# A change to a kernel

A Trainium2 kernel in raw Bass. Each change is traced through the code before it is run; then its result is given, and at the end why.

## The inputs

From the reference program:

~~~python
D_MODEL = 2048
BATCH = 1
SEQ = 256
DEPTH = 2
N_MIXERS = 2
RMS_EPS = 1e-6
LN_EPS = 1e-5
CONV_WIDTH = 31
DA_HEADS = 8
DA_HEAD_DIM = D_MODEL // (2 * DA_HEADS)
DA_V_DIM = 2 * DA_HEAD_DIM
ROPE_THETA = 500000.0
ROT_DIM = DA_HEAD_DIM // 4
Q_BLOCK = 128
D_FF = 5504
FFN_CONV_WIDTH = 3
N_CONF = (DEPTH + 1) // 2
N_ATTN = DEPTH // 2
kernel_name = "hybrid_conformer_diffattn_convffn"
_drawn_inputs = setup_inputs
def setup_inputs(seed: int = 0) -> dict:
    key = jax.random.key(seed)
    ks = jax.random.split(key, 32)
    f32 = jnp.float32
    D, F = D_MODEL, D_FF
    def nrm(k, shape, scale):
        return jax.random.normal(k, shape, f32) * scale
    x = jax.random.normal(ks[0], (BATCH, SEQ, D), f32)
    positions = jnp.broadcast_to(jnp.arange(SEQ, dtype=jnp.int32)[None, :], (BATCH, SEQ))
    return {
        "x": x,
        "positions": positions,
        "norm_mix": 1.0 + nrm(ks[1], (DEPTH, D), 0.01),
        "norm_ffn": 1.0 + nrm(ks[2], (DEPTH, D), 0.01),
        "norm_final": 1.0 + nrm(ks[3], (D,), 0.01),
        "conv_w_in": nrm(ks[4], (N_CONF, D, 2 * D), D ** -0.5),
        "conv_b_in": nrm(ks[5], (N_CONF, 2 * D), 0.01),
        "conv_dw": nrm(ks[6], (N_CONF, CONV_WIDTH, D), CONV_WIDTH ** -0.5),
        "conv_dw_b": nrm(ks[7], (N_CONF, D), 0.01),
        "conv_ln_g": 1.0 + nrm(ks[8], (N_CONF, D), 0.01),
        "conv_ln_b": nrm(ks[9], (N_CONF, D), 0.01),
        "conv_w_out": nrm(ks[10], (N_CONF, D, D), D ** -0.5),
        "conv_b_out": nrm(ks[11], (N_CONF, D), 0.01),
        "attn_w_qkv": nrm(ks[12], (N_ATTN, D, 2 * DA_HEADS * DA_HEAD_DIM * 2 + DA_HEADS * DA_V_DIM), D ** -0.5),
        "attn_lq1": nrm(ks[13], (N_ATTN, DA_HEAD_DIM), 0.1),
        "attn_lk1": nrm(ks[14], (N_ATTN, DA_HEAD_DIM), 0.1),
        "attn_lq2": nrm(ks[15], (N_ATTN, DA_HEAD_DIM), 0.1),
        "attn_lk2": nrm(ks[16], (N_ATTN, DA_HEAD_DIM), 0.1),
        "attn_subln_g": 1.0 + nrm(ks[17], (N_ATTN, DA_V_DIM), 0.01),
        "attn_w_o": nrm(ks[18], (N_ATTN, DA_HEADS * DA_V_DIM, D), (DA_HEADS * DA_V_DIM) ** -0.5),
        "ffn_w_gate": nrm(ks[19], (DEPTH, D, F), D ** -0.5),
        "ffn_w_up": nrm(ks[20], (DEPTH, D, F), D ** -0.5),
        "ffn_dw": nrm(ks[21], (DEPTH, FFN_CONV_WIDTH, F), FFN_CONV_WIDTH ** -0.5),
        "ffn_dw_b": nrm(ks[22], (DEPTH, F), 0.01),
        "ffn_w_down": nrm(ks[23], (DEPTH, F, D), F ** -0.5),
    }
def setup_inputs(seed=0):
    import zlib
    import numpy as np
    out = dict(_drawn_inputs(seed))
    spreads = {}
    factors = {'norm_mix': 5.653,
     'norm_ffn': 6.009,
     'norm_final': 34.613,
     'conv_b_in': 5.719,
     'conv_ln_g': 5.95,
     'conv_ln_b': 5.543,
     'conv_b_out': 9.286,
     'attn_lq1': 64.0,
     'attn_lk1': 51.52,
     'attn_subln_g': 64.0,
     'ffn_dw_b': 8.0,
     'conv_dw_b': 6.0,
     'attn_lq2': 5.556,
     'attn_lk2': 6.058}
    for name, (base, spread) in spreads.items():
        noise = np.random.default_rng([zlib.crc32(name.encode()), seed]).standard_normal(out[name].shape)
        drawn = base * np.exp(spread * noise) if base else spread * noise
        out[name] = __import__('jax').numpy.asarray(drawn.astype(out[name].dtype))
    for name, factor in factors.items():
        out[name] = (out[name] * factor).astype(out[name].dtype)
    return out
~~~

## The kernel

This version passes the check below. Parts that the changes do not touch are left out, as marked.

~~~python
from contextlib import ExitStack
import numpy as np
import concourse.bass as bass
from concourse import mybir
P = 128
F32 = mybir.dt.float32
F32R = mybir.dt.float32r
I32 = mybir.dt.int32
ALU = mybir.AluOpType
ACT = mybir.ActivationFunctionType
AX = mybir.AxisListType
HEADS = 8
# ... lines 13 to 16 left out
X_PARTS = 4
STAGES = 4
PIECES = 4
BANKS = 4
BLOCK_TILES = 16
# ... lines 22 to 36 left out
    forward, inverse, kernel = [np.ones(n)], [np.ones(n) / n], [np.ones(n)]
# ... lines 38 to 46 left out
    forward, inverse, kernel = (np.array(m) for m in (forward, inverse, kernel))
# ... lines 48 to 50 left out
        part = slice(h * m, (h + 1) * m)
# ... lines 52 to 60 left out
        self.engine, self.sem, self.base, self.i, self.per, self.k = engine, sem, 0, 0, 0, 0
# ... lines 62 to 73 left out
    def wait(self, k=None):
        self.engine.wait_ge(self.sem, self.value(self.k if k is None else k))
def trunk(nc, x_in, positions, norm_mix, norm_ffn, norm_final, conv_w_in, conv_b_in, conv_dw, conv_dw_b,
          conv_ln_g, conv_ln_b, conv_w_out, conv_b_out, attn_w_qkv, attn_lq1, attn_lk1, attn_lq2, attn_lk2,
          attn_subln_g, attn_w_o, ffn_w_gate, ffn_w_up, ffn_dw, ffn_dw_b, ffn_w_down, rope_rows, dft_rows, out):
    _, T, D = x_in.shape
# ... lines 80 to 83 left out
    KD, KF, TB = D // P, F // P, T // P
# ... lines 85 to 90 left out
    WIDE = 4 * P
    KB = BLOCK_TILES // 4
    CH = D // WIDE
    ND = (KF + KB - 1) // KB
    NB = {"conv_in": KD // KB, "conv_out": KD // KB, "down0": ND, "v": KD // KB, "wo": KD // KB, "down1": ND}
    B, C = {}, {}
    blocks = units = 0
    for name, nb, ncks in [("conv_in", 2 * CH * KD // KB, 2 * CH * TB), ("conv_out", CH * KD // KB, CH * TB), ("up0", 2 * KF, 2 * KF),
                           ("down0", CH * ND, CH * TB), ("qk", 2 * KD, 2 * KD), ("v", CH * KD // KB, CH * TB),
                           ("wo", CH * KD // KB, CH * TB), ("up1", 2 * KF, 2 * KF), ("down1", CH * ND, CH * TB)]:
        B[name], C[name] = blocks, units
        blocks, units = blocks + nb, units + ncks
    BLOCKS = blocks
    ORDER = {name: [(c, j) for c in range(2 * CH if name == "conv_in" else CH) for j in range(NB[name])] for name in NB}
# ... lines 105 to 108 left out
    ENDS = {name: {ORDER[name].index((c, NB[name] - 1)): c for c in range(CH)} for name in NB}
    SHORT = {B[name] + ND * c + ND - 1 for name in ("down0", "down1") for c in range(CH)}
    def depth(n):
        return KF - KB * (ND - 1) if n in SHORT else KB
# ... lines 113 to 118 stand in the diff
    GATE = {"up0": 0, "up1": KF}
    BATCH = 1
# ... lines 121 to 125 left out
    STAT = {name: n for n, name in enumerate(["input", "conv_out", "down0", "wo", "down1"])}
    with ExitStack() as ctx:
        def sb(name, shape, dt=F32, stack=ctx):
            return stack.enter_context(nc.sbuf_tensor("sb_" + name, shape, dt))
        def sem(name):
            return ctx.enter_context(nc.semaphore(name))
        sb("lead", [P, 224])
        stage = sb("stage", [P, STAGES, BLOCK_TILES * P])
        w_hi = sb("w_hi", [P, PIECES, BLOCK_TILES // 2 * P], F32R)
        w_lo = sb("w_lo", [P, PIECES, BLOCK_TILES // 2 * P], F32R)
        resid = sb("resid", [P, TB, D])
# ... lines 137 to 140 left out
        normed = sb("normed", [P, KD, 2 * T], F32R)
        ident = sb("ident", [P, P])
        ones = sb("ones", [P, P])
        mask = sb("mask", [P, 3, P])
# ... lines 145 to 148 left out
        row_scale = sb("row_scale", [P, len(STAT), TB])
# ... lines 150 to 155 left out
        par_d = sb("par_d", [P, 4 * KD])
# ... lines 157 to 169 left out
        conv_mem = ExitStack()
        conv_op = sb("conv_op", [P, KD, 2 * T], F32R, stack=conv_mem)
        conv_mem.close()
        conv_mem = ExitStack()
        glu_op = sb("glu_op", [P, TB, 2, WIDE], F32R, stack=conv_mem)
        prod_op = sb("prod_op", [P, TB, 2, 2, WIDE], F32R, stack=conv_mem)
        prod = sb("prod", [P, TB * 2, WIDE], stack=conv_mem)
        in_rows = sb("in_rows", [P, 2, 2, WIDE], stack=conv_mem)
        tap_rows = sb("tap_rows", [P, 2, D], stack=conv_mem)
        dft_hi = sb("dft_hi", [P, 6, P], F32R, stack=conv_mem)
        dft_lo = sb("dft_lo", [P, 6, P], F32R, stack=conv_mem)
        conv = sb("conv", [P, TB, D], stack=conv_mem)
        rows_c = sb("rows_c", [2 * KD + 2, P], stack=conv_mem)
        rows_f = sb("rows_f", [2 * KF, FTAPS + 1, P], stack=conv_mem)
        pos_i = sb("pos_i", [ROT, T], I32, stack=conv_mem)
        turns_2pi = sb("turns_2pi", [ROT, T], stack=conv_mem)
        conv_mem.close()
        start_mem = ExitStack()
        lam_rows = sb("lam_rows", [P, 4, P], stack=start_mem)
# ... lines 189 to 195 stand in the diff
        kern_op = sb("kern_op", [STACK, 2, P], F32R, stack=start_mem)
        sb("before_conv", [P, 2 * TB * 2 * WIDE + TB * 2 * WIDE + 2 * 2 * WIDE + 2 * D + 2 * 6 * P
                           - 8 * P - D - 2 * P], stack=start_mem)
        taps_op = sb("taps_op", [STACK, D], F32R, stack=start_mem)
# ... lines 200 to 221 left out
        attn_mem.close()
# ... lines 223 to 229 stand in the diff
            sem, ["par_d_loaded", "par_c_loaded", "par_f_loaded", "rope_loaded", "lam_loaded", "stored"])
        hi_ready, lo_ready, pieces_done = map(sem, ["hi_ready", "lo_ready", "pieces_done"])
        evacuated = sem("evacuated")
        corr_ready = sem("corr_ready")
        gate_ready, gate_acted = sem("gate_ready"), sem("gate_acted")
        value_ready, operand_hi, operand_ready = map(sem, ["value_ready", "operand_hi", "operand_ready"])
        squared, sq_ready, root_ready, diag_row_ready, stat_ready, rms_ready = map(
            sem, ["squared", "sq_ready", "root_ready", "diag_row_ready", "stat_ready", "rms_ready"])
        resid_turned = sem("resid_turned")
        bias_loaded, gain_loaded, gained, const_ready = map(sem, ["bias_loaded", "gain_loaded", "gained", "const_ready"])
        consts_ready = sem("consts_ready")
        par_turned, par_kept = sem("par_turned"), sem("par_kept")
# ... lines 242 to 246 left out
        gate_opened, glu_ready, glu_high, glu_split, forward_done = map(
            sem, ["gate_opened", "glu_ready", "glu_high", "glu_split", "forward_done"])
        prod_ready, prod_high, prod_split, inverse_done, conv_kept = map(
            sem, ["prod_ready", "prod_high", "prod_split", "inverse_done", "conv_kept"])
        ln_ready, ln_rooted, ln_scaled, ln_turned, ln_silu = map(
            sem, ["ln_ready", "ln_rooted", "ln_scaled", "ln_turned", "ln_silu"])
        qk_ready, scored, biased, exped, prob_ready, prob_turned, prob_kept = map(
            sem, ["qk_ready", "scored", "biased", "exped", "prob_ready", "prob_turned", "prob_kept"])
        o_ready, o_squared, o_summed, o_stat, o_root, o_normed = map(
            sem, ["o_ready", "o_squared", "o_summed", "o_stat", "o_root", "o_normed"])
# ... lines 257 to 262 stand in the diff
            return w.rearrange("(k p) (c n) -> p k c n", p=P, n=P)
# ... lines 264 to 266 left out
        w_in_r = rows_of(conv_w_in[0])
# ... lines 268 to 274 left out
        def _(sp):
# ... lines 276 to 298 left out
            def conv_in_block(at):
                c, j = ORDER["conv_in"][at]
                first = WIDE * (c // 2) + (0 if c % 2 else D)
                if at >= STAGES:
                    sp.wait_ge(lo_ready, 2 * (at - STAGES) + 2)
# ... lines 304 to 310 stand in the diff
                cols = slice(WIDE * c, WIDE * (c + 1))
                for n, v in enumerate((conv_b_in[0:1, D:2 * D], conv_b_in[0:1, 0:D])):
                    sp.dma_start(in_rows[:, c % 2, n, :], v[:, cols].to_broadcast([P, WIDE])
                                 ).then_inc(in_rows_loaded, 16)
            def load_dw_bias(c):
                if c == 0:
                    sp.wait_ge(prod_cleared, 1)
                else:
                    sp.wait_ge(prod_split, 4 * c)
# ... lines 320 to 330 stand in the diff
            sp.dma_start(rows_t[:, :], conv_dw).then_inc(taps_loaded, 16)
            load_in_rows(0)
            for at in range(STAGES + 1, 2 * STAGES):
                conv_in_block(at)
            load_in_rows(1)
            for v, at in ((conv_ln_g, 0), (conv_ln_b, KD), (attn_subln_g, 2 * KD)):
                v = v[0].rearrange("(c p) -> c p", p=P)
                sp.dma_start(rows_c[at:at + v.shape[0], :], v).then_inc(par_c_loaded, 16)
            for n, v in enumerate((attn_lq1, attn_lq2, attn_lk1, attn_lk2)):
                sp.dma_start(lam_rows[:, n, :], v[0:1, :].to_broadcast([P, P])).then_inc(lam_loaded, 16)
# ... lines 341 to 366 left out
            def load_gain():
                sp.wait_ge(pieces_done, 2 * B["down1"])
                sp.dma_start(gain_rows[:, :], norm_final.rearrange("(b d) -> b d", b=1).to_broadcast([P, D])
# ... lines 370 to 388 stand in the diff
                                        channel_multiplier=1).then_inc(consts_ready, 1)
# ... lines 390 to 413 left out
            nc.gpsimd.tensor_scalar(quot[:, :], ang[:, :], -1.0, None, ALU.mult).then_inc(angle_ready, 1)
# ... lines 415 to 424 stand in the diff
                nc.scalar.activation(warm[:, at:at + 1], const[:, 0:1], func)
# ... lines 426 to 439 stand in the diff
                                     ACT.Copy).then_inc(corr_ready, 1)
            def operand(i, dst, src, scale, oper):
                nc.scalar.activation(dst, src, ACT.Copy, scale=scale).then_inc(operand_hi, 1)
            def squares(n, c, unit0):
                for b in range(TB):
                    act.wait_ge(evacuated, BANKS + unit0 + TB * c + b + 1)
                    act.wait_ge(squared, TB * (CH * n + c) + b)
                    nc.scalar.activation(square[:, :], resid[:, b, WIDE * c:WIDE * (c + 1)], ACT.Square,
                                         accum_out=sq_parts[:, n, b, c:c + 1]).then_inc(squared, 1)
            def rms_root(n):
# ... lines 450 to 457 stand in the diff
                for b in range(TB):
                    if q or b:
                        act.wait_ge(squared, TB * q + b)
                    nc.scalar.activation(square[:, :], resid[:, b, WIDE * q:WIDE * (q + 1)], ACT.Square,
# ... lines 462 to 466 left out
            def glu_hi(c):
                for b in range(TB):
                    act.wait_ge(glu_ready, TB * c + b + 1)
                    if c:
                        act.wait_ge(forward_done, 4 * (c - 1) + 2 * b + 2)
# ... lines 472 to 478 stand in the diff
                        act.wait_ge(dw_bias_loaded, 16 * TB * (c + 1))
                    nc.scalar.activation(prod_op[0:ROWS, b, m, 0, :], prod[0:ROWS, 2 * b + m, :], ACT.Copy).then_inc(prod_high, 1)
            def keep_conv(c, b, banks):
                act.wait_ge(inverse_done, TB * c + b + 1)
                if (c, b) == (CH - 1, TB - 1):
                    act.wait_ge(conv_measured, TB * CH)
                nc.scalar.activation(conv[:, b, WIDE * c:WIDE * (c + 1)], banks[:, b, :], ACT.Copy).then_inc(conv_kept, 1)
            def taps_hi():
                act.wait_ge(taps_loaded, 16)
                act.wait_ge(dft_loaded, 16)
                nc.scalar.activation(kern_op[:, :, :], dft_in[0:STACK, 6:8, :], ACT.Copy).then_inc(taps_high, 1)
                nc.scalar.activation(taps_op[:, :], rows_t[:, :], ACT.Copy).then_inc(taps_high, 1)
            def keep_taps(n):
                act.wait_ge(taps_turned, n + 1)
                nc.scalar.activation(tap_rows[0:HALF, n % 2, WIDE * (n // 2):WIDE * (n // 2 + 1)],
                                     aux[0:HALF, n % BANKS, :], ACT.Copy).then_inc(taps_kept, 1)
# ... lines 495 to 502 stand in the diff
            x_hi(1)
            for at in range(len(ORDER["conv_in"]) - 1):
                c, j = divmod(at, 8)
                hi(0, (0, at + 2), 0)
# ... lines 507 to 509 left out
                if at == X_PARTS:
                    taps_hi()
# ... lines 512 to 520 stand in the diff
                if at == 7:
                    act.wait_ge(dft_loaded, 16)
                    nc.scalar.activation(dft_hi[:, :, :], dft_in[:, 0:6, :], ACT.Copy).then_inc(dft_high, 1)
# ... lines 524 to 533 left out
                if at == 15:
                    act.wait_ge(angle_abs, 1)
                    nc.scalar.activation(cos_t[:, :], cos_t[:, :], ACT.Sin, bias=const[0:ROT, 2:3],
                                         scale=-1.0).then_inc(angle_acted, 1)
# ... lines 538 to 546 stand in the diff
            warm_up(ACT.Sqrt)
# ... lines 548 to 692 left out
            for b in range(TB):
                act.wait_ge(evacuated, BANKS + C["down1"] + TB * (CH - 1) + b + 1)
# ... lines 695 to 698 left out
                nc.scalar.activation(row_scale[:, n, b:b + 1], sq_sum[:, n, b:b + 1], ACT.Sqrt, bias=const[:, 0:1],
                                     scale=1.0 / D).then_inc(root_ready, 1)
                if b == 0:
                    act.wait_ge(rms_ready, len(STAT))
# ... lines 703 to 708 stand in the diff
            def lo(i, n, h):
                per, first = n
                size, off = columns(first)[h], h * columns(first)[0]
                dve.wait_ge(hi_ready, 2 * per * i + 2 * first + h + 1)
                slot = (2 * first + h) % PIECES
                nc.vector.tensor_tensor(w_lo[:, slot, 0:size], stage[:, first % STAGES, off:off + size],
                                        w_hi[:, slot, 0:size].bitcast(F32), ALU.subtract).then_inc(lo_ready, 1)
# ... lines 716 to 744 left out
            nc.vector.memset(const[:, 2:3], float(np.pi / 2)).then_inc(const_ready, 1)
# ... lines 746 to 755 stand in the diff
                dve.wait_ge(pieces_done, 2 * (8 * c + 4))
                for b in range(TB):
                    nc.vector.scalar_tensor_tensor(out=gate_t[b], in0=acc[:, b, :], scalar=row_scale[:, 0, b:b + 1],
# ... lines 759 to 775 stand in the diff
                                        ALU.subtract).then_inc(glu_split, 1)
# ... lines 777 to 798 left out
            def taps_lo():
                dve.wait_ge(taps_high, 2)
                nc.vector.tensor_tensor(kern_op[64:STACK, :, :], dft_in[64:STACK, 6:8, :],
                                        kern_op[64:STACK, :, :].bitcast(F32), ALU.subtract).then_inc(taps_ready, 1)
                nc.vector.tensor_tensor(taps_op[32:64, :], rows_t[32:64, :], taps_op[32:64, :].bitcast(F32),
                                        ALU.subtract).then_inc(taps_ready, 1)
            def norm_split(k):
                dve.wait_ge(operand_hi, OPER["norm"] + k + 1)
# ... lines 807 to 814 stand in the diff
            x_lo(1)
            for at in range(len(ORDER["conv_in"]) - 1):
                c, j = divmod(at, 8)
# ... lines 818 to 828 left out
                    prod_lo(c - 1, j - 3)
# ... lines 830 to 836 stand in the diff
                    nc.vector.memset(prod[:, :, :], 0.0).then_inc(prod_cleared, 1)
                if at == 7:
                    dve.wait_ge(dft_high, 1)
                    nc.vector.tensor_tensor(dft_lo[:, :, :], dft_in[:, 0:6, :], dft_hi[:, :, :].bitcast(F32),
# ... lines 841 to 846 stand in the diff
                                                    aux[:, 0, k * 2 * KF:(k + 1) * 2 * KF
                                                        ].rearrange("p (l f) -> p l f", l=2))
                    ins.then_inc(par_kept, 1)
# ... lines 850 to 855 stand in the diff
                    own.wait()
# ... lines 857 to 865 left out
            last = CH - 1
# ... lines 867 to 1133 left out
            last = KD // 4 - 1
# ... lines 1135 to 1144 left out
            project("wo", 3, ahead=3)
            up("up1", 1, "wo")
# ... lines 1147 to 1153 stand in the diff
            def last_scale(b):
                dve.wait_ge(squared, TB * (CH * n + CH - 1) + b + 1)
                nc.vector.tensor_reduce(sq_sum[:, n, b:b + 1], sq_parts[:, n, b, :], AX.X, ALU.add).then_inc(sq_ready, 1)
                dve.wait_ge(root_ready, n + b + 1)
                nc.vector.reciprocal(row_scale[:, n, b:b + 1], row_scale[:, n, b:b + 1]).then_inc(rms_ready, 1)
            def last_tail(b):
                dve.wait_ge(rms_ready, n + b + 1)
                cols = resid[:, b, D - WIDE:D]
                nc.vector.scalar_tensor_tensor(out=cols, in0=cols, scalar=row_scale[:, n, b:b + 1],
                                               in1=gain_rows[:, D - WIDE:D], op0=ALU.mult,
# ... lines 1164 to 1175 stand in the diff
        def _(pe):
            def block_mm(i, blocks_per_turn, block_n, chunk_n, operand, arrivals=(), halfway=None):
                bank = chunk_n % BANKS
                pe.wait_ge(evacuated, 4 * i + chunk_n + 1)
                k = 0
                for h in range(2):
                    pe.wait_ge(lo_ready, 2 * blocks_per_turn * i + 2 * block_n + h + 1)
                    slot = (2 * block_n + h) % PIECES
                    if h == 1 and halfway:
                        halfway()
                    for q in range(0, KD // 2, 2):
# ... lines 1187 to 1191 left out
                        for p in (q, q + 1):
                            ins = low_product(bank, slot, p, operand, k + p, k + p == KD - 1)
# ... lines 1194 to 1201 left out
            def wide_block(name, at, operand, tiles, arrivals=(), halfway=None, between=None):
                c, j = ORDER[name][at]
                first = C[name] + TB * c
                n = B[name] + at
# ... lines 1206 to 1217 stand in the diff
                            if tile == k:
                                pe.wait_ge(operand_ready, count)
                        wide = slice(WIDE * q, WIDE * (q + 1))
                        for b in range(TB):
                            bank = (first + b) % BANKS
                            high, low = operand[:, k, b * P:(b + 1) * P], operand[:, k, T + b * P:T + (b + 1) * P]
                            nc.tensor.matmul(acc[:, bank, :], high, w_hi[:, slot, wide], start=k == 0, stop=False)
                            nc.tensor.matmul(acc[:, bank, :], high, w_lo[:, slot, wide], start=False, stop=False)
# ... lines 1226 to 1246 stand in the diff
                if c > 0:
                    pe.wait_ge(operand_ready, OPER[name] + 4 * c)
                for f in range(4):
                    k = 4 * c + f
                    for b in range(TB):
                        ins = nc.tensor.transpose(aux[:, f, b * P:(b + 1) * P], resid[:, b, k * P:(k + 1) * P],
                                                  ident[:, :])
                    ins.then_inc(resid_turned, 1)
# ... lines 1255 to 1262 stand in the diff
            def stat(n):
                pe.wait_ge(diag_row_ready, TB * n)
                for b in range(TB):
                    ins = nc.tensor.matmul(aux[:, 3, T + b * P:T + (b + 1) * P], ones[:, :], diag_row[:, b, :],
                                           start=True, stop=True)
                ins.then_inc(stat_ready, 1)
            def turn_rows(bank, at, src, rows):
                return nc.tensor.transpose(aux[:, bank, at:at + rows], src, ident[0:rows, 0:rows])
# ... lines 1271 to 1281 stand in the diff
                        ins = nc.tensor.transpose(aux[:, k % BANKS, b * P:(b + 1) * P], resid[:, b, k * P:(k + 1) * P],
                                                  ident[:, :])
                    ins.then_inc(x_turned, 1)
            def turn_taps(n):
                if n == 0:
                    pe.wait_ge(taps_ready, 2)
                    pe.wait_ge(operand_ready, OPER["x"] + KD)
                if n >= BANKS:
                    pe.wait_ge(taps_kept, n + 1 - BANKS)
                nc.tensor.matmul(aux[0:HALF, n % BANKS, :], kern_op[:, n % 2, 0:HALF],
                                 taps_op[:, WIDE * (n // 2):WIDE * (n // 2 + 1)], start=True, stop=True
# ... lines 1293 to 1299 stand in the diff
                    ins = turn_rows(0, k * 2 * KF, rows_f[:, k, :], 2 * KF)
                ins.then_inc(par_turned, 1)
            def triple(out, stationary, moving, begin, end):
                (s_hi, s_lo), (m_hi, m_lo) = stationary, moving
# ... lines 1304 to 1316 stand in the diff
                               (glu_op[:, b, 0, :], glu_op[:, b, 1, :]), True, True).then_inc(forward_done, 1)
            def inverse(c, banks):
                for b in range(TB):
                    for source in range(b + 1):
                        for m in range(2):
                            at = 2 + 2 * (b - source) + m
                            pe.wait_ge(prod_split, 4 * c + 2 * source + m + 1)
# ... lines 1324 to 1334 stand in the diff
                    turn_x(at + 1)
# ... lines 1336 to 1354 stand in the diff
                pe.wait_ge(ln_ready, b + 1)
                keep_clock(aux[:, 3, 0:P], 4)
            def turn_norm(q):
                pe.wait_ge(ln_scaled, TB * (q + 1))
                for k in range(4 * q, 4 * q + 4):
                    if q:
                        pe.wait_ge(ln_silu, k + 1 - BANKS)
                    for b in range(TB):
                        ins = nc.tensor.transpose(aux[:, k % BANKS, b * P:(b + 1) * P], conv[:, b, k * P:(k + 1) * P],
# ... lines 1364 to 1500 left out
~~~

## The check

Each version is built for the chip and then run in the instruction-level simulator with its race detector on. The run must end, and the outputs must be finite and agree with the reference within bounds. A version can fail by a data race, a semaphore race, a deadlock, NaN or inf, wrong values, a read of memory that it has not written, or a refusal by the build. The simulator fills memory that was never written with NaN and refuses most reads of bytes that still belong to an earlier tile. The race detector takes semaphore waits and drains, with what follows from them, as order. Queue order serves between TensorE's matmuls and transposes, except in the row-tile case below; on another engine it does not order a compute instruction's write after an earlier compute instruction's read, whatever the distance. It also counts as data races, when nothing orders them, two engines on one PSUM bank and 32-partition quadrant, reads included; two matmuls from different row tiles of one tiling mode into one bank and quadrant; and two Pool instructions in which different Q7 cores both read or both write the same 16 partitions, the cores being counted from each operand's start partition. A wait on an engine's compute instruction covers its earlier compute instructions. Most reads of SBUF or PSUM bytes last written under another tensor's name are refused, padding included.

## Change 1, to the kernel above

~~~diff
--- before.py
+++ after.py
@@ -113,6 +113,7 @@
     def columns(n):
         return [WIDE * min(KB // 2, depth(n) - h) for h in (0, KB // 2)]
     CONSTS = 6
+    TAP_TURNS = {6: (0, 1), 7: (2, 3, 4), 8: (5, 6, 7)}
     CORR, n = {}, 0
     for name, count in [("up0", 2 * KF), ("qk", 2 * KD), ("v", 0), ("up1", 2 * KF)]:
         CORR[name], n = n, n + count
@@ -189,7 +190,7 @@
         lam_prod = sb("lam_prod", [P, 2, P], stack=start_mem)
         lam_sum = sb("lam_sum", [P, 8], stack=start_mem)
         lam_exp = sb("lam_exp", [P, 8], stack=start_mem)
-        rows_d = sb("rows_d", [4 * KD, P], stack=start_mem)
+        rows_d = sb("rows_d", [2 * KD, 2, P], stack=start_mem)
         sb("before_prod_op", [P, TB * 2 * WIDE - 7 * P - 16], stack=start_mem)
         dft_in = sb("dft_in", [P, 8, P], stack=start_mem)
         rows_t = sb("rows_t", [STACK, D], stack=start_mem)
@@ -223,7 +224,9 @@
         hidden = sb("hidden", [P, KF, 2 * T], F32R)
         acc = ctx.enter_context(nc.psum_tensor("acc", [P, BANKS, 2 * T], F32))
         aux = ctx.enter_context(nc.psum_tensor("aux", [P, 4, 2 * T], F32))
-        first_landed = sem("first_landed")
+        tile_landed = [sem(f"tile_landed{q}") for q in range(2)]
+        x_first, first_hi, first_lo, rows_done, source_done = map(
+            sem, ["x_first", "first_hi", "first_lo", "rows_done", "source_done"])
         landed = [sem(f"landed{s}") for s in range(STAGES)]
         x_loaded = [sem(f"x_loaded{h}") for h in range(X_PARTS)]
         par_d_loaded, par_c_loaded, par_f_loaded, rope_loaded, lam_loaded, stored = map(
@@ -257,6 +260,7 @@
         angle_ready, angle_abs, angle_acted, lam_summed, lam_exped = map(
             sem, ["angle_ready", "angle_abs", "angle_acted", "lam_summed", "lam_exped"])
         row_scaled = [sem(f"row_scaled{b}") for b in range(TB)]
+        third_scaled = sem("third_scaled")
         tail_scaled = [sem(f"tail_scaled{b}") for b in range(TB)]
         dve_step, pool_step = sem("dve_step"), sem("pool_step")
         def tiled(w):
@@ -304,7 +308,8 @@
                 dst = stage[:, at % STAGES, :].rearrange("p (k n) -> p k n", n=WIDE)
                 at_half = KB // 2 if at == 0 else 0
                 if at_half:
-                    sp.dma_start(dst[:, 0:at_half, :], w_in_r[:, 0:at_half, first:first + WIDE]).then_inc(first_landed, 16)
+                    sp.dma_start(dst[:, 0, :], w_in_r[:, 0, first:first + WIDE]).then_inc(tile_landed[0], 16)
+                    load_x(2 * P, D // X_PARTS).then_inc(x_loaded[0], 16)
                 sp.dma_start(dst[:, at_half:KB, :], w_in_r[:, KB * j + at_half:KB * (j + 1), first:first + WIDE]
                              ).then_inc(landed[at % STAGES], 16)
             def load_in_rows(c):
@@ -320,11 +325,13 @@
                 for b in range(TB):
                     sp.dma_start(prod[HALF:ROWS, 2 * b, :], conv_dw_b[0:1, WIDE * c:WIDE * (c + 1)]
                                  ).then_inc(dw_bias_loaded, 16)
+            def load_x(begin, end):
+                return sp.dma_start(resid[:, :, begin:end], x_in[0].rearrange("(b p) d -> p b d", p=P)[:, :, begin:end])
             width = D // X_PARTS
-            for h in range(X_PARTS):
-                sp.dma_start(resid[:, :, h * width:(h + 1) * width],
-                             x_in[0].rearrange("(b p) d -> p b d", p=P)[:, :, h * width:(h + 1) * width]
-                             ).then_inc(x_loaded[h], 16)
+            load_x(0, 2 * P).then_inc(x_first, 16)
+            conv_in_block(0)
+            for h in range(1, X_PARTS):
+                load_x(h * width, (h + 1) * width).then_inc(x_loaded[h], 16)
                 conv_in_block(h)
             conv_in_block(STAGES)
             sp.dma_start(dft_in[:, :, :], dft_rows).then_inc(dft_loaded, 16)
@@ -370,19 +377,22 @@
                              ).then_inc(gain_loaded, 16)
             wide("down1", down_r[1], load_gain)
             out_v = out[0].rearrange("(b p) d -> b p d", p=P)
-            for b, scaled_rows, cols in ((0, tail_scaled, slice(D - WIDE, D)), (0, row_scaled, slice(0, D - WIDE)),
-                                         (1, row_scaled, slice(0, D - WIDE)), (1, tail_scaled, slice(D - WIDE, D))):
-                sp.wait_ge(scaled_rows[b], 1)
+            pieces = ((0, tail_scaled[0], slice(D - WIDE, D)), (0, row_scaled[0], slice(0, D - WIDE)),
+                      (1, third_scaled, slice(D - 2 * WIDE, D - WIDE)), (1, row_scaled[1], slice(0, D - 2 * WIDE)),
+                      (1, tail_scaled[1], slice(D - WIDE, D)))
+            for b, scaled_rows, cols in pieces:
+                sp.wait_ge(scaled_rows, 1)
                 sp.dma_start(out_v[b][:, cols], resid[:, b, cols]).then_inc(stored, 16)
-            sp.wait_ge(stored, 16 * 2 * TB)
+            sp.wait_ge(stored, 16 * len(pieces))
         @block.gpsimd
         def _(pool):
             nc.gpsimd.memset(ident[:, :], 0.0).then_inc(consts_ready, 1)
-            nc.gpsimd.memset(mask[:, :, :], 0.0).then_inc(consts_ready, 1)
             nc.gpsimd.memset(ones[:, :], 1.0).then_inc(consts_ready, 1)
-            pool.wait_ge(consts_ready, 3)
+            pool.wait_ge(consts_ready, 2)
             nc.gpsimd.affine_select(out=ident[:, :], in_=ident[:, :], compare_op=ALU.not_equal, fill=1.0, base=0,
                                     pattern=[[-1, P]], channel_multiplier=1).then_inc(consts_ready, 1)
+            nc.gpsimd.memset(mask[:, :, :], 0.0).then_inc(consts_ready, 1)
+            pool.wait_ge(consts_ready, 4)
             for b in (0, 2):
                 nc.gpsimd.affine_select(out=mask[:, b, :], in_=mask[:, b, :], compare_op=ALU.is_ge,
                                         fill=-3.0e38, base=0, pattern=[[-1, P]],
@@ -415,10 +425,9 @@
             own.done()
         @block.scalar
         def _(act):
-            at = 0
-            for v in (norm_mix.rearrange("l (c p) -> (l c) p", p=P), norm_ffn.rearrange("l (c p) -> (l c) p", p=P)):
-                act.dma_start(rows_d[at:at + v.shape[0], :], v).then_inc(par_d_loaded, 16)
-                at += v.shape[0]
+            act.dma_start(rows_d[:, 0, :], norm_mix.rearrange("l (c p) -> (l c) p", p=P)).then_inc(par_d_loaded, 16)
+            act.dma_start(stage[:, 0, WIDE:2 * WIDE], conv_w_in[0][P:2 * P, D:D + WIDE]).then_inc(tile_landed[1], 16)
+            act.dma_start(rows_d[:, 1, :], norm_ffn.rearrange("l (c p) -> (l c) p", p=P)).then_inc(par_c_loaded, 16)
             act.dma_start(rope_c[:, :], rope_rows).then_inc(rope_loaded, 16)
             act.dma_start(pos_i[:, :], positions[0:1, :].to_broadcast([ROT, T])).then_inc(rope_loaded, 16)
             def warm_up(func, at=0):
@@ -426,14 +435,16 @@
             def hi(i, n, h):
                 per, first = n
                 size, off = columns(first)[h], h * columns(first)[0]
-                if first == 0 and h == 0:
-                    act.wait_ge(first_landed, 16)
-                elif h == 0 or first == 0:
+                if h == 0 or first == 0:
                     act.wait_ge(landed[first % STAGES], 16 * (per // STAGES * i + first // STAGES + 1))
                 if 2 * first + h >= PIECES:
                     act.wait_ge(pieces_done, 2 * per * i + 2 * first + h + 1 - PIECES)
                 nc.scalar.activation(w_hi[:, (2 * first + h) % PIECES, 0:size],
                                      stage[:, first % STAGES, off:off + size], ACT.Copy).then_inc(hi_ready, 1)
+            def hi_tile(q):
+                act.wait_ge(tile_landed[q], 16)
+                nc.scalar.activation(w_hi[:, 0, WIDE * q:WIDE * (q + 1)], stage[:, 0, WIDE * q:WIDE * (q + 1)],
+                                     ACT.Copy).then_inc(hi_ready if q else first_hi, 1)
             def copy_corr(i, base_block, block_n, chunk_n, corr_n):
                 act.wait_ge(pieces_done, 2 * 4 * i + 2 * (base_block + block_n) + 2)
                 nc.scalar.activation(corr[:, chunk_n % BANKS, :], acc[:, chunk_n % BANKS, T:2 * T],
@@ -450,8 +461,8 @@
                 act.wait_ge(sq_ready, n + 1)
                 nc.scalar.activation(row_scale[:, n, :], sq_sum[:, n, :], ACT.Sqrt, bias=const[:, 0:1],
                                      scale=1.0 / D).then_inc(root_ready, 1)
-            def x_hi(q):
-                for k in range(4 * q, 4 * q + 4):
+            def x_hi(q, part=range(4)):
+                for k in [4 * q + f for f in part]:
                     act.wait_ge(x_turned, k + 1)
                     operand(0, normed[:, k, 0:T], aux[:, k % BANKS, 0:T], par_d[:, k:k + 1], 0)
             def x_squares(q):
@@ -472,7 +483,10 @@
                     nc.scalar.activation(glu_op[:, b, 0, :], value_t[b], ACT.Copy).then_inc(glu_high, 1)
             def prod_hi(c, b):
                 if c:
-                    act.wait_ge(inverse_done, TB * c)
+                    if b == 0:
+                        act.wait_ge(source_done, c)
+                    else:
+                        act.wait_ge(inverse_done, TB * c)
                 for m in range(2):
                     act.wait_ge(prod_ready, 4 * c + 2 * b + m + 1)
                     if b == 0 and m == 0:
@@ -495,8 +509,10 @@
             act.wait_ge(par_kept, 1)
             act.wait_ge(const_ready, 3)
             warm_up(ACT.Square)
-            x_hi(0)
-            hi(0, (0, 0), 0)
+            for q in range(2):
+                x_hi(0, [q])
+                hi_tile(q)
+            x_hi(0, [2, 3])
             hi(0, (0, 0), 1)
             hi(0, (0, 1), 0)
             hi(0, (0, 1), 1)
@@ -512,9 +528,8 @@
                     rms_root(STAT["input"])
                 if j == 4:
                     open_gate(c)
-                if 5 <= at < 9:
-                    keep_taps(2 * (at - 5))
-                    keep_taps(2 * (at - 5) + 1)
+                for n in TAP_TURNS.get(at, ()):
+                    keep_taps(n)
                 if 0 < c < CH - 1 and j == 6:
                     for b in range(TB):
                         keep_conv(c - 1, b, aux)
@@ -538,9 +553,9 @@
                     nc.scalar.activation(sin_t[:, :], sin_t[:, :], ACT.Sin, scale=rope_c[:, 1:2]).then_inc(angle_acted, 1)
             last = CH - 1
             glu_hi(last)
-            for b in range(TB):
-                keep_conv(last - 1, b, acc)
+            keep_conv(last - 1, 0, acc)
             prod_hi(last, 0)
+            keep_conv(last - 1, 1, acc)
             prod_hi(last, 1)
             keep_conv(last, 0, aux)
             hi(0, (0, B["conv_out"] + 1), 0)
@@ -703,6 +718,10 @@
                     act.wait_ge(gained, TB * (CH - 1))
                     rows = resid[:, 0, 0:D - WIDE]
                     nc.scalar.activation(rows, rows, ACT.Copy, scale=row_scale[:, n, 0:1]).then_inc(row_scaled[0], 1)
+                else:
+                    act.wait_ge(rms_ready, len(STAT) + 1)
+                    rows = resid[:, 1, D - 2 * WIDE:D - WIDE]
+                    nc.scalar.activation(rows, rows, ACT.Copy, scale=row_scale[:, n, 1:2]).then_inc(third_scaled, 1)
         @block.vector
         def _(dve):
             own = Steps(dve, dve_step)
@@ -746,10 +765,19 @@
             def keep(n, dst, src):
                 dve.wait_ge(par_turned, n + 1)
                 nc.vector.tensor_copy(dst, src).then_inc(par_kept, 1)
-            keep(0, par_d[:, :], acc[:, 0, 0:4 * KD])
+            dve.wait_ge(consts_ready, CONSTS)
+            keep(0, par_d[:, 0:2 * KD], acc[:, 0, 0:2 * KD])
             dve.wait_ge(par_kept, 1)
-            def x_lo(q):
-                for k in range(4 * q, 4 * q + 4):
+            def lo_tile(q):
+                if q:
+                    dve.wait_ge(hi_ready, 1)
+                else:
+                    dve.wait_ge(first_hi, 1)
+                cols = slice(WIDE * q, WIDE * (q + 1))
+                nc.vector.tensor_tensor(w_lo[:, 0, cols], stage[:, 0, cols], w_hi[:, 0, cols].bitcast(F32),
+                                        ALU.subtract).then_inc(lo_ready if q else first_lo, 1)
+            def x_lo(q, part=range(4)):
+                for k in [4 * q + f for f in part]:
                     low_part(normed[:, k, :], aux[:, k % BANKS, 0:T], par_d[:, k:k + 1], OPER["x"] + k + 1)
             def keep_gate(c):
                 dve.wait_ge(in_rows_loaded, 16 * 2 * (c + 1))
@@ -759,17 +787,21 @@
                                                    in1=in_rows[:, c % 2, 0, :], op0=ALU.mult,
                                                    op1=ALU.add).then_inc(evacuated, 1)
             def glu(c):
-                dve.wait_ge(pieces_done, 2 * (8 * c + 8))
                 for b in range(TB):
+                    if c == CH - 1 and b == 0:
+                        dve.wait_ge(rows_done, 1)
+                    else:
+                        dve.wait_ge(pieces_done, 2 * (8 * c + 8))
                     nc.vector.scalar_tensor_tensor(out=value_t[b], in0=acc[:, TB + b, :], scalar=row_scale[:, 0, b:b + 1],
                                                    in1=in_rows[:, c % 2, 1, :], op0=ALU.mult,
                                                    op1=ALU.add).then_inc(evacuated, 1)
-                    if b:
+                    if b and c < CH - 1:
                         glu_lo(c, b - 1)
                     dve.wait_ge(evacuated, BANKS + 4 * c + TB + b + 1)
                     dve.wait_ge(gate_opened, TB * c + b + 1)
                     nc.vector.tensor_tensor(value_t[b], value_t[b], gate_t[b], ALU.mult).then_inc(glu_ready, 1)
-                glu_lo(c, TB - 1)
+                    if b or c == CH - 1:
+                        glu_lo(c, b)
             def glu_lo(c, b):
                 dve.wait_ge(glu_high, TB * c + b + 1)
                 nc.vector.tensor_tensor(glu_op[:, b, 1, :], value_t[b], glu_op[:, b, 0, :].bitcast(F32),
@@ -807,8 +839,10 @@
                 nc.vector.tensor_tensor(conv_op[:, k, T:2 * T], corr[:, k % BANKS, :],
                                         conv_op[:, k, 0:T].bitcast(F32), ALU.subtract).then_inc(operand_ready, 1)
             own.turn(0, 1 + 3)
-            x_lo(0)
-            lo(0, (0, 0), 0)
+            for q in range(2):
+                x_lo(0, [q])
+                lo_tile(q)
+            x_lo(0, [2, 3])
             lo(0, (0, 0), 1)
             lo(0, (0, 1), 0)
             lo(0, (0, 1), 1)
@@ -830,7 +864,8 @@
                 if 0 < c < CH - 1 and j == 6:
                     for b in range(TB):
                         measure_conv(c - 1, b)
-                lo(0, (0, at + 2), 1)
+                if at != 9:
+                    lo(0, (0, at + 2), 1)
                 if at < 2:
                     x_lo(at + 2)
                 if at == 5:
@@ -841,6 +876,7 @@
                                             ALU.subtract).then_inc(dft_ready, 1)
                 if at == 9:
                     keep(1, par_c[:, :], aux[:, 1, 0:2 * KD + 2])
+                    nc.vector.tensor_copy(par_d[:, 2 * KD:4 * KD], aux[:, 1, 2 * T - 2 * KD:2 * T])
                     dve.wait_ge(par_turned, 3)
                     for k in range(FTAPS + 1):
                         ins = nc.vector.tensor_copy(par_f[:, :, k * KF:(k + 1) * KF],
@@ -850,6 +886,7 @@
                     dve.wait_ge(par_kept, 3)
                     own.mark(nc.vector.tensor_scalar(subln[:, :], par_c[:, 2 * KD:2 * KD + 2], 1.0 - LAMBDA_INIT, None,
                                                      ALU.mult))
+                    lo(0, (0, at + 2), 1)
                 if at == 6:
                     dve.wait_ge(lam_loaded, 64)
                     own.mark(nc.vector.tensor_tensor(lam_prod[:, :, :], lam_rows[:, 0:2, :], lam_rows[:, 2:4, :], ALU.mult))
@@ -1147,7 +1184,10 @@
             project("down1", None)
             n = STAT["down1"]
             def last_rows(b):
-                dve.wait_ge(pieces_done, 2 * (B["down1"] + CH * ND - 1) + b + 1)
+                if b == 0:
+                    dve.wait_ge(rows_done, 2)
+                else:
+                    dve.wait_ge(pieces_done, 2 * (B["down1"] + CH * ND))
                 cols = resid[:, b, D - WIDE:D]
                 unit = C["down1"] + TB * (CH - 1) + b
                 nc.vector.tensor_tensor(cols, acc[:, unit % BANKS, :], cols, ALU.add).then_inc(evacuated, 1)
@@ -1164,12 +1204,12 @@
                                                op1=ALU.mult).then_inc(tail_scaled[b], 1)
             last_rows(0)
             last_scale(0)
+            last_tail(0)
             last_rows(1)
-            last_tail(0)
             last_scale(1)
             dve.wait_ge(gained, TB * (CH - 1))
             dve.wait_ge(rms_ready, n + 2)
-            rows = resid[:, 1, 0:D - WIDE]
+            rows = resid[:, 1, 0:D - 2 * WIDE]
             nc.vector.tensor_scalar(rows, rows, row_scale[:, n, 1:2], None, ALU.mult).then_inc(row_scaled[1], 1)
             last_tail(1)
         @block.tensor
@@ -1206,12 +1246,15 @@
                 if j == 0:
                     pe.wait_ge(evacuated, first + TB)
                 for h in range(2):
-                    pe.wait_ge(lo_ready, 2 * n + h + 1)
+                    if n or h:
+                        pe.wait_ge(lo_ready, 2 * n + h + 1)
                     slot = (2 * n + h) % PIECES
                     if h == 1 and halfway:
                         halfway()
                     for q in range(columns(n)[h] // WIDE):
                         k = KB * j + KB // 2 * h + q
+                        if n == 0 and h == 0:
+                            pe.wait_ge(lo_ready if q else first_lo, 1)
                         if between:
                             between(at, KB // 2 * h + q)
                         for tile, count in arrivals:
@@ -1226,21 +1269,28 @@
                             ins = nc.tensor.matmul(acc[:, bank, :], low, w_hi[:, slot, wide], start=False,
                                                    stop=k == tiles - 1)
                     ins.then_inc(pieces_done, 1)
-            def last_block(name, operand, tiles):
-                at = CH * NB[name] - 1
-                n, first = B[name] + at, C[name] + TB * (CH - 1)
-                pe.wait_ge(lo_ready, 2 * n + 2)
+            def rows_first(name, end, blocks, operand, tiles):
+                c = ORDER[name][end][0]
+                first = C[name] + TB * c
+                pe.wait_ge(lo_ready, 2 * (B[name] + end) + 2)
                 for b in range(TB):
                     bank = (first + b) % BANKS
-                    for k in range(tiles - depth(n), tiles):
-                        h, q = divmod(k - KB * ORDER[name][at][1], KB // 2)
-                        slot, wide = (2 * n + h) % PIECES, slice(WIDE * q, WIDE * (q + 1))
-                        high, low = operand[:, k, b * P:(b + 1) * P], operand[:, k, T + b * P:T + (b + 1) * P]
-                        nc.tensor.matmul(acc[:, bank, :], high, w_hi[:, slot, wide], start=False, stop=False)
-                        nc.tensor.matmul(acc[:, bank, :], high, w_lo[:, slot, wide], start=False, stop=False)
-                        ins = nc.tensor.matmul(acc[:, bank, :], low, w_hi[:, slot, wide], start=False,
-                                               stop=k == tiles - 1)
-                    ins.then_inc(pieces_done, 1)
+                    for at in blocks:
+                        n = B[name] + at
+                        for h in range(2):
+                            slot = (2 * n + h) % PIECES
+                            for q in range(columns(n)[h] // WIDE):
+                                k = KB * ORDER[name][at][1] + KB // 2 * h + q
+                                wide = slice(WIDE * q, WIDE * (q + 1))
+                                high, low = operand[:, k, b * P:(b + 1) * P], operand[:, k, T + b * P:T + (b + 1) * P]
+                                nc.tensor.matmul(acc[:, bank, :], high, w_hi[:, slot, wide], start=False, stop=False)
+                                nc.tensor.matmul(acc[:, bank, :], high, w_lo[:, slot, wide], start=False, stop=False)
+                                ins = nc.tensor.matmul(acc[:, bank, :], low, w_hi[:, slot, wide], start=False,
+                                                       stop=k == tiles - 1)
+                            if b == TB - 1:
+                                ins.then_inc(pieces_done, 1)
+                    if b == 0:
+                        ins.then_inc(rows_done, 1)
             def turn_resid(name, c):
                 n = STAT[name]
                 pe.wait_ge(evacuated, BANKS + C[name] + TB * (c + 1))
@@ -1255,8 +1305,8 @@
             def project(name, operand, tiles, arrivals, between=None, turn=True):
                 for at, (c, j) in enumerate(ORDER[name]):
                     before = ENDS[name].get(at - 1) if turn else None
-                    if not turn and at == CH * NB[name] - 1:
-                        last_block(name, operand, tiles)
+                    if not turn and at == CH * NB[name] - 2:
+                        rows_first(name, at + 1, [at, at + 1], operand, tiles)
                         break
                     wide_block(name, at, operand, tiles, arrivals if c == 0 else (),
                                None if before is None else lambda: turn_resid(name, before), between)
@@ -1271,11 +1321,11 @@
             def keep_clock(out, count):
                 for _ in range(count):
                     nc.tensor.matmul(out, ones[:, :], ident[:, :], start=True, stop=True)
-            pe.wait_ge(consts_ready, CONSTS)
-            keep_clock(acc[:, 3, 0:P], 10)
-            def turn_x(q):
-                pe.wait_ge(x_loaded[q], 16)
-                for k in range(4 * q, 4 * q + 4):
+            pe.wait_ge(consts_ready, 3)
+            keep_clock(acc[:, 3, 0:P], 5)
+            def turn_x(q, part=range(4)):
+                pe.wait_ge(x_first if q == 0 and 0 in part else x_loaded[q], 16)
+                for k in [4 * q + f for f in part]:
                     if q:
                         pe.wait_ge(operand_ready, OPER["x"] + k + 1 - BANKS)
                     for b in range(TB):
@@ -1293,7 +1343,8 @@
                                  ).then_inc(taps_turned, 1)
             def turn_params():
                 pe.wait_ge(taps_kept, 2 * CH)
-                pe.wait_ge(par_c_loaded, 16 * 3)
+                pe.wait_ge(par_c_loaded, 16 * 4)
+                turn_rows(1, 2 * T - 2 * KD, rows_d[:, 1, :], 2 * KD)
                 turn_rows(1, 0, rows_c[:, :], 2 * KD + 2).then_inc(par_turned, 1)
                 pe.wait_ge(par_f_loaded, 16 * 4)
                 for k in range(FTAPS + 1):
@@ -1304,13 +1355,13 @@
                 nc.tensor.matmul(out, s_hi, m_hi, start=begin, stop=False)
                 nc.tensor.matmul(out, s_hi, m_lo, start=False, stop=False)
                 return nc.tensor.matmul(out, s_lo, m_hi, start=False, stop=end)
-            def forward(c):
+            def forward(c, rows=range(TB)):
                 if c == 0:
                     pe.wait_ge(dft_ready, 1)
                     pe.wait_ge(par_kept, 3)
                 elif c < CH - 1:
                     pe.wait_ge(conv_kept, TB * c)
-                for b in range(TB):
+                for b in rows:
                     pe.wait_ge(glu_split, TB * c + b + 1)
                     for m in range(2):
                         triple(aux[0:HALF, 2 * b + m, :], (dft_hi[:, m, 0:HALF], dft_lo[:, m, 0:HALF]),
@@ -1324,11 +1375,15 @@
                             ins = triple(banks[:, b, :], (dft_hi[0:ROWS, at, :], dft_lo[0:ROWS, at, :]),
                                          (prod_op[0:ROWS, source, m, 0, :], prod_op[0:ROWS, source, m, 1, :]),
                                          source == 0 and m == 0, source == b and m == 1)
+                        if b and source == 0:
+                            ins.then_inc(source_done, 1)
                     ins.then_inc(inverse_done, 1)
-            pe.wait_ge(par_d_loaded, 16 * 2)
-            nc.tensor.transpose(acc[:, 0, 0:4 * KD], rows_d[:, :], ident[0:4 * KD, 0:4 * KD]).then_inc(par_turned, 1)
-            turn_x(0)
-            keep_clock(acc[:, 3, 0:P], 8)
+            pe.wait_ge(par_d_loaded, 16)
+            nc.tensor.transpose(acc[:, 0, 0:2 * KD], rows_d[:, 0, :], ident[0:2 * KD, 0:2 * KD]).then_inc(par_turned, 1)
+            turn_x(0, [0, 1])
+            keep_clock(acc[:, 3, 0:P], 4)
+            turn_x(0, [2, 3])
+            keep_clock(acc[:, 3, 0:P], 2)
             pe.wait_ge(par_kept, 1)
             def start_x(at, k):
                 if at < X_PARTS - 1 and k == 2:
@@ -1336,19 +1391,23 @@
             for at in range(len(ORDER["conv_in"])):
                 c, j = divmod(at, 8)
                 halfway = None
-                if 5 <= at < 9:
-                    halfway = lambda: (turn_taps(2 * (at - 5)), turn_taps(2 * (at - 5) + 1))
+                if at in TAP_TURNS:
+                    halfway = lambda: [turn_taps(n) for n in TAP_TURNS[at]]
                 elif at == 9:
                     halfway = turn_params
                 elif c > 0 and j == 2:
                     halfway = lambda: forward(c - 1)
                 elif 0 < c < CH - 1 and j == 5:
                     halfway = lambda: inverse(c - 1, aux)
+                if at == len(ORDER["conv_in"]) - 1:
+                    rows_first("conv_in", at, [at], normed, KD)
+                    break
                 wide_block("conv_in", at, normed, KD, [(k, OPER["x"] + k + 1) for k in range(KD)] if at < 4 else (),
                            halfway, start_x)
             pe.wait_ge(evacuated, BANKS + C["conv_out"] - TB)
+            forward(CH - 1, [0])
             inverse(CH - 2, acc)
-            forward(CH - 1)
+            forward(CH - 1, [1])
             inverse(CH - 1, aux)
             keep_clock(aux[:, 3, 0:P], 10)
             for b in range(TB):
~~~

### Trace

**Step 1. The hunks in order.**
- `TAP_TURNS` moves eight tap turns to blocks 6, 7 and 8.
- `rows_d` goes from `[4 * KD, P]` to `[2 * KD, 2, P]`, inside `start_mem`.
- New semaphores replace `first_landed`; `third_scaled` is added.
- SP: tile 0 of block 0 and the x quarter go in smaller DMAs. The output goes in five pieces.
- Pool: `mask` memset moves behind the `ident` select.
- ACT: `norm_mix` goes to `rows_d[:, 0]`, `norm_ffn` to `rows_d[:, 1]` (counted on `par_c_loaded`); tile 1 of block 0 comes by an ACT DMA; `hi_tile`; split `x_hi`; `source_done` in `prod_hi`; part of the last row block is scaled on ACT.
- DVE: `lo_tile`, split `x_lo`, a `par_d` upper-half copy at block 9, `rows_done` waits, a later `lo` at block 9.
- PE: `rows_first`, split `turn_x`, `forward(c, rows)`, `rows_d[:, 1]` turned in `turn_params`.

**Step 2. Constants.** KD = 16, TB = 2, WIDE = 512, KB = 4, CH = 4, KF = 43, ND = 11. `conv_in` has 32 blocks, eight per `c` in the loops.

**Step 3. Block 0 in pieces: do the counts hold?** `hi_tile(0)` waits `tile_landed[0]` and raises `first_hi`; `hi_tile(1)` raises `hi_ready` to 1. `lo_tile` mirrors this with `first_lo` and `lo_ready`. PE skips `lo_ready` for n = h = 0, then takes `pe.wait_ge(lo_ready if q else first_lo, 1)` per tile. The half still adds one to each counter, so `hi(0, (0, 0), 1)` yields 2 as before. Tiles 2 and 3 are gated by `landed[0]`: 16. `turn_x(0, [0, 1])` needs columns 0 to 255 from `x_first`; `[2, 3]` waits `x_loaded[0]`, raised by the DMA inside block 0. The counts hold.

**Step 4. Taps.** At block 7, turn 4 needs `taps_kept` 1, given at ACT's block 6. At block 8, turns 5, 6, 7 need 2, 3, 4, given at ACT's block 7, whose last keep waits for turn 4. No cycle appears there.

**Step 5. Tails.** `rows_first("conv_in", 31, [31], ...)` raises `rows_done` after row block 0, and both `pieces_done` steps in row block 1: total 64, which `glu` waits on for b = 1. For `down1`, blocks 42 and 43 hold all four slots at once. Block 43's highs need only the pieces of block 41, so `lo_ready` can arrive. `rows_done` reaches 2. Row blocks use different banks, so DVE reads one bank while PE writes another. `stored` is 16 × 5, matching five DMAs. ACT scales columns 1024 to 1535 of row 1, DVE 0 to 1023, and the tail 1536 to 2047; these are disjoint.

**Step 6. `source_done`.** For c, PE raises it after source 0 of b = 1, hence after every read of source 0 for that c. `prod_hi(c, 0)` waits for value c, which is c earlier raises. It closes there.

**Step 7. Where does `rows_d` now lie?** Offsets are in floats from the start of the shared region. `start_mem` opens after `conv_mem.close()`, so `lam_rows` begins where `glu_op` begins. The filler `TB * 2 * WIDE - 7 * P - 16` confirms it: 4P + 2P + 8 + 8 + P fills up to `prod_op`. Now:
- `lam_rows` 0 to 512, `lam_prod` to 768, `lam_sum` and `lam_exp` to 784;
- `rows_d` 784 to 1040, with `rows_d[:, 1, :]` at 912 to 1040.

The filler is unchanged, so what follows moves by 128 floats. `dft_in` is at 2176 to 3200, `rows_t` to 5248, `kern_op` to 5504, all inside `prod_op` (2048 to 6144). `taps_op` is at 16000 to 18048, inside `conv` (15872 to 19968). That shift alone harms nothing printed.

**Step 8. Who else writes 912 to 1040?** `glu_op` is `[P, TB, 2, WIDE]`: row block 0 high 0 to 512, row block 0 low 512 to 1024, row block 1 high 1024 to 1536. So `rows_d[:, 1, :]` shares 112 floats with `glu_op[:, 0, 1, :]` and 16 with `glu_op[:, 1, 0, :]`. Before the change `rows_d` ended at 912 and PE read it during start-up. Now the second half is read by `turn_rows(1, 2 * T - 2 * KD, rows_d[:, 1, :], 2 * KD)` in `turn_params`, the halfway point of block 9.

**Step 9. Is `glu_op` written before that read?** `glu(0)` waits `pieces_done` 2 * 8 = 16, the end of block 7. `glu_lo(0, 0)` then writes 512 to 1024, and `glu_hi(0)` for b = 1 writes 1024 to 1536. The call sites of `glu` and `glu_hi` inside the loops are left out. The printed bounds are these. `forward(0)` sits at the halfway point of block 10 and waits `glu_split` 1 and 2. DVE's `lo(0, (0, 12), 1)` in iteration 10 needs pieces of block 10 that follow `forward(0)`. So `glu(0)` comes before that `lo`, and block 7's end makes iteration 8 the natural place. Only a place after the block 9 turn would save the read, and it would make PE wait in block 10.

**Step 10. Does any wait hold the `glu_op` writes back until PE has read?** `glu(0)` waits on `pieces_done`, `evacuated` and `gate_opened`; `glu_lo` waits on `glu_high`. None is raised by `turn_params`. `par_turned` is awaited only in `keep` and directly in the block 9 part of DVE. Nothing printed protects `rows_d[:, 1]`.

**Step 11. Race or refused read?** PE's `turn_params` waits `taps_kept` 8, raised by ACT in iteration 8. If `glu_hi(0)` stands ahead of the tap keeps in that iteration, the ACT write for b = 1 is ordered before PE's read. So is `glu_lo(0, 0)`, because `if b and c < CH - 1: glu_lo(c, b - 1)` precedes the second `glu_ready`, which `glu_hi` awaits. The read is then ordered, but of bytes belonging to `glu_op`. If ACT has the reverse order, the pair is unordered. In time, PE must still run block 8 and half of block 9 after block 7, while the glu chain is a handful of 512-column instructions. The overwrite therefore lands first either way.

**Step 12. Remaining places.** `par_c_loaded` 16 * 4 matches three SP loads plus one ACT load. The `par_d` upper copy on DVE follows `keep(1)`'s `par_turned` 2, which covers the earlier transpose; `par_kept` 3 covers the copy. In bank 1, columns 480 to 511 and 0 to 33 are disjoint. Pool: `consts_ready` 3 for PE means `ident` and `ones` are done, and the later `mask` steps still count to six with one kept increment.

**Step 13. Weighing.** The counters, slots and banks close. The one open place is `rows_d[:, 1, :]`, placed over `glu_op` and read at block 9, after `glu(0)` may start and very probably has written. The forecast is a refused read of bytes last written as `glu_op`. A data race on the same bytes is the second possibility, depending on the unprinted ACT order. A pass would need `glu(0)` to come after the block 9 turn.

Verdict before the run: it reads memory that it has not written, or goes out of bounds (chance of passing: 10 in 100).

### Result

The version failed with a data race.

~~~text
RaceCondition: Single-core race (core 0)
WRITE(sb_glu_op) without proper synchronization with prior op READ(sb_rows_d) which is PE instruction #281, but this WRITE is only synchronized with PE instructions through #256.
Prior Instruction I-4879 :  PE Matmult wait:S[par_c_loaded]>=64 out=[dt.float32@aux_set+992:[[2048, 128], [1, 32]]] in=[dt.float32@sb_ident_set:[[128, 32], [1, 32]], dt.float32@sb_rows_d_set+128:[[256, 32], [1, 128]]] start_tensor_calc=True stop_tensor_calc=True is_transpose=True tile_size=(32, 128) tile_position=(0, 0) 
Current Instruction I-2589 : DVE TensorTensor wait:S[glu_high]>=1 out=[dt.float32r@sb_glu_op_set+512:[[2048, 128], [1, 512]]] in=[dt.float32@sb_summed_set:[[512, 128], [1, 512]], dt.float32@sb_glu_op_set:[[2048, 128], [1, 512]]] op=AluOpType.subtract  update:S[glu_split]++1
~~~

## Trying a fix

Steps 8 to 10 found it: `sb_rows_d_set+128`, 912 to 1040, is PE #281's read in `turn_params`; DVE's I-2589, `glu_lo(0, 0)`, writes `glu_op` 512 to 1024, ordered only through #256. The rows need memory untouched until that turn: `prod_op`'s, written only after `forward(0)`.

~~~diff
--- before.py
+++ after.py
@@ -191,11 +191,11 @@
         lam_sum = sb("lam_sum", [P, 8], stack=start_mem)
         lam_exp = sb("lam_exp", [P, 8], stack=start_mem)
-        rows_d = sb("rows_d", [2 * KD, 2, P], stack=start_mem)
-        sb("before_prod_op", [P, TB * 2 * WIDE - 7 * P - 16], stack=start_mem)
+        sb("before_prod_op", [P, TB * 2 * WIDE - 6 * P - 16], stack=start_mem)
         dft_in = sb("dft_in", [P, 8, P], stack=start_mem)
         rows_t = sb("rows_t", [STACK, D], stack=start_mem)
         kern_op = sb("kern_op", [STACK, 2, P], F32R, stack=start_mem)
+        rows_d = sb("rows_d", [2 * KD, 2, P], stack=start_mem)
         sb("before_conv", [P, 2 * TB * 2 * WIDE + TB * 2 * WIDE + 2 * 2 * WIDE + 2 * D + 2 * 6 * P
-                           - 8 * P - D - 2 * P], stack=start_mem)
+                           - 8 * P - D - 4 * P], stack=start_mem)
         taps_op = sb("taps_op", [STACK, D], F32R, stack=start_mem)
         start_mem.close()
~~~

`rows_d` lies at 5376 to 5632, inside `prod_op[:, 1, 1, 0, :]`, whose ACT write waits `prod_ready` 4, likely behind `forward_done` and so behind the turn. The fillers put `dft_in` back at 2048 and `taps_op` at 15872, so space does not grow. The risk is a hidden fault: `prod_hi(last, 0)` now precedes `keep_conv(last - 1, 1, acc)`, a deadlock if unprinted DVE code measures that row block first. Chance of passing: 76 in 100.

The patched version passed the check.

The run confirms that this placement passes with no race or deadlock; the patched version was not run on a chip. It cures the fault: both halves of `rows_d` leave `glu_op`'s floats, with no wait added and nothing of the change given up. That `prod_op`'s memory is written only after `forward(0)` is a guess: the lines that raise `prod_ready` are left out. Each hunk was not tested alone.

## Why change 1 failed

The rule is the check's: only waits, drains and what follows from them order two engines. Before the change all of `rows_d` was turned at the start, so `glu`'s wait on `pieces_done` 16 covered the read. A chip could be harmed: the Trainium skill's architecture overview calls unsynchronised access by independent engines a real hazard, and GLU data would become `norm_ffn` gains.

The trace in hindsight. Steps 7, 8 and 10 found the cause: the overlap, and that nothing printed holds the write back. Step 11 then went wrong with "The overwrite therefore lands first either way". It set PE's remaining work against "a handful of 512-column instructions", a guess about speed, and assumed that it decides. The message shows the opposite order in this run: the PE read came first. Step 10's finding already pointed to a data race, whichever side is faster.

Step 13 repeated the mistake by ranking the refused read first and the race second. Step 11 rightly allowed that an early `glu_hi(0)` would order the write before the read, but nothing printed established that case. Step 4 has a slip that decides nothing: the `taps_kept` 2 that turn 5 needs is given at ACT's block 6, by `keep_taps(0)` and `keep_taps(1)`; only 3 and 4 come from block 7.

The 16 floats shared with `glu_op[:, 1, 0, :]` are a further exposure of the same kind, not named by the message. The patched version has neither overlap, since `rows_d` lies inside `prod_op`.

To carry over. When a change delays the read of a buffer that shares its bytes with a later tensor, look for order, by waits, drains and what follows from them, from the new read to each write of that tensor that touches the shared bytes. If a write has none, and nothing orders it before the read either, forecast a race, without estimating which engine gets there first.
